# A change to a kernel

A Trainium2 kernel in raw Bass. Each change is traced through the code before it is run; then its result is given, and at the end why.

## The inputs

From the reference program:

~~~python
D_MODEL = 2048
BATCH = 1
SEQ = 256
DEPTH = 1
DEC_BATCH = 8
DEC_SEQ = 8
PAST_LEN = 256
PAGE_SIZE = 128
GLA_HEADS = 4
GLA_DK = 128
GLA_DV = 256
GLA_KW = GLA_HEADS * GLA_DK
GLA_VW = GLA_HEADS * GLA_DV
GLA_RANK = 16
GLA_TAU = 16.0
GLA_CHUNK = 64
FOX_HEADS = 8
FOX_DH = 128
FOX_W = FOX_HEADS * FOX_DH
FOX_BLOCK = 128
D_FF = ((8 * D_MODEL + 3 * 256 - 1) // (3 * 256)) * 256
EPS = 1e-6
IN_SPLITS = (GLA_KW, GLA_KW, GLA_VW, GLA_VW, GLA_RANK, FOX_W, FOX_W, FOX_W, FOX_HEADS, D_MODEL, D_MODEL)
D_IN = 2 * GLA_KW + 2 * GLA_VW + GLA_RANK + 3 * FOX_W + FOX_HEADS + 2 * D_MODEL
kernel_name = 'gla_fox_parallel_hybrid_step'
_drawn_inputs = setup_inputs
def setup_inputs(seed: int = 0) -> dict:
    key = jax.random.key(seed)
    ks = jax.random.split(key, 24)
    f32 = jnp.float32
    n_pages = PAST_LEN // PAGE_SIZE
    n_pool = (DEC_BATCH * n_pages * 5) // 4
    nrm = lambda k, shape, scale: jax.random.normal(k, shape, f32) * scale
    gain = lambda k, shape: 1.0 + 0.02 * jax.random.normal(k, shape, f32)
    page_table = jax.random.permutation(ks[6], n_pool)[: DEC_BATCH * n_pages].reshape(DEC_BATCH, n_pages).astype(jnp.int32)
    return {
        'x_prompt': nrm(ks[0], (BATCH, SEQ, D_MODEL), 1.0),
        'x_sample': nrm(ks[1], (DEC_BATCH, DEC_SEQ, D_MODEL), 1.0),
        'cache_k': nrm(ks[2], (DEPTH, n_pool, PAGE_SIZE, FOX_HEADS, FOX_DH), 1.0),
        'cache_v': nrm(ks[3], (DEPTH, n_pool, PAGE_SIZE, FOX_HEADS, FOX_DH), 1.0),
        'cache_lf': jax.nn.log_sigmoid(2.0 + jax.random.normal(ks[4], (DEPTH, n_pool, PAGE_SIZE, FOX_HEADS), f32)),
        'state_gla': nrm(ks[5], (DEPTH, DEC_BATCH, GLA_HEADS, GLA_DK, GLA_DV), 0.5),
        'page_table': page_table,
        'g_attn': gain(ks[7], (DEPTH, D_MODEL)),
        'w_in': nrm(ks[8], (DEPTH, D_MODEL, D_IN), D_MODEL ** -0.5),
        'w_gla_a2': nrm(ks[9], (DEPTH, GLA_RANK, GLA_KW), GLA_RANK ** -0.5),
        'b_gla_a': nrm(ks[10], (DEPTH, GLA_KW), 0.1),
        'b_fox_f': 2.0 + nrm(ks[11], (DEPTH, FOX_HEADS), 0.1),
        'g_gla_norm': gain(ks[12], (DEPTH, GLA_VW)),
        'w_pa': nrm(ks[13], (DEPTH, GLA_VW, D_MODEL), GLA_VW ** -0.5),
        'w_pb': nrm(ks[14], (DEPTH, FOX_W, D_MODEL), FOX_W ** -0.5),
        'w_o': nrm(ks[15], (DEPTH, D_MODEL, D_MODEL), D_MODEL ** -0.5),
        'g_ffn': gain(ks[16], (DEPTH, D_MODEL)),
        'w_gate': nrm(ks[17], (DEPTH, D_MODEL, D_FF), D_MODEL ** -0.5),
        'w_up': nrm(ks[18], (DEPTH, D_MODEL, D_FF), D_MODEL ** -0.5),
        'w_down': nrm(ks[19], (DEPTH, D_FF, D_MODEL), D_FF ** -0.5),
        'g_final': gain(ks[20], (D_MODEL,)),
    }
def setup_inputs(seed=0):
    import zlib
    import numpy as np
    out = dict(_drawn_inputs(seed))
    spreads = {}
    factors = {'g_gla_norm': 8.0, 'g_ffn': 4.158, 'g_final': 8.266, 'cache_lf': 3.441}
    for name, (base, spread) in spreads.items():
        noise = np.random.default_rng([zlib.crc32(name.encode()), seed]).standard_normal(out[name].shape)
        drawn = base * np.exp(spread * noise) if base else spread * noise
        out[name] = __import__('jax').numpy.asarray(drawn.astype(out[name].dtype))
    for name, factor in factors.items():
        out[name] = (out[name] * factor).astype(out[name].dtype)
    return out
~~~

## The kernel

This version passes the check below. Parts that the changes do not touch are left out, as marked.

~~~python
from contextlib import ExitStack
import numpy as np
import concourse.bass as bass
from concourse import mybir
F32 = mybir.dt.float32
F32R = mybir.dt.float32r
I32 = mybir.dt.int32
I8 = mybir.dt.int8
ALU = mybir.AluOpType
ACT = mybir.ActivationFunctionType
AX = mybir.AxisListType.X
ds = bass.ds
P = 128
EPS = 1e-6
NEVER = -3.0e38
SLOTS = 4
LEAD = 2
UNIT = 8
D, SEQ, NB, NT = 2048, 256, 8, 8
SAMPLE = NB * NT
T = SEQ + SAMPLE
GH, DK, DV = 4, 128, 256
FH, DH = 8, 128
PAGE, PAGES, POOL = 128, 2, 20
RANK = 16
KT = D // P
VT = DV // P
CH = 64
# ... lines 29 to 44 left out
TURNS, JOBS = GH, 20
TURN_UNITS = 2 * JOBS
U_PROJECT = 2
# ... lines 48 to 52 left out
J_PROJECT = 1
J_MERGE = J_PROJECT + TURNS * JOBS
# ... lines 55 to 57 left out
V0, V1, Q, K, R0, R1, FOX, GATES = 0, 1, 2, 3, 4, 5, 6, 12
G_ATTN, G_FFN, G_FINAL, G_GLA, B_GLA, B_FOX = 0, KT, 2 * KT, 3 * KT, 3 * KT + GH * VT, 3 * KT + GH * VT + GH
FOX_AT = (21, 31)
SIGNALS = """
weights_landed_0 weights_landed_1 weights_landed_2 weights_landed_3 pages_landed gains_landed a2_landed lf_past_landed
x_landed_0 x_landed_1 x_landed_2 x_landed_3 x_landed_4 x_landed_5 x_landed_6 x_landed_7
# ... lines 64 to 70 stand in the diff
gla_sum_spread gla_mean_ready gla_rstd_rough gla_out_ready gla_high_ready gla_low_ready
fox_rows_ready fox_qk_done fox_v_turned fox_logits_done fox_scores_ready fox_max_ready fox_tok_copies fox_exp_ready
fox_rows_done fox_probs_ready fox_max_s_ready fox_probs_turned fox_probs_t_ready fox_exp_s_ready fox_probs_s_ready
# ... lines 74 to 85 left out
def hybrid_step(nc, xT, cache_kT, cache_v, cache_lf, state_gla, page_table, gains_in, w_gla_a2, w_narrow, w_project,
                w_merge, w_out, w_gate_up, w_down_a, w_down_b, yT, state_prompt, state_sample, kT, vT, lfT):
    with ExitStack() as ctx:
# ... lines 89 to 91 left out
        high = sb("weights_high", [P, SLOTS, UNIT * P], F32R)
        low = sb("weights_low", [P, SLOTS, UNIT * P], F32R)
        a_high = sb("a_high", [P, KT, T], F32R)
        a_low = sb("a_low", [P, KT, T], F32R)
        b_high = sb("b_high", [P, KT, T], F32R)
        b_low = sb("b_low", [P, KT, T], F32R)
        gates = sb("gates", [P, 2 * KT, T])
        fox_qkv = sb("fox_qkv", [P, 2, 3, T])
        rstd_x = sb("rstd_x", [P, T])
        aux = sb("aux", [P, T])
        area = sb("area", [P, 6656])
# ... lines 103 to 106 left out
        def part(at, *shape, rows=P, start=0):
            n = 1
            for s in shape:
                n *= s
            v = area[start:start + rows, at:at + n]
            if len(shape) == 2:
                v = v.rearrange("p (a b) -> p a b", a=shape[0])
            return v
        x_raw = gates[:, 0:KT, :]
        decay_all = gates[:, 24:28, :]
        gla_v = gates[0:CH, 28:32, :].rearrange("p a b -> p (a b)").rearrange("p (c v) -> p c v", c=NC + 1)
        squares_x = gates[:, 16:20, :].rearrange("p (c a) b -> p c (a b)", c=2)
# ... lines 119 to 124 stand in the diff
        k_end = part(0, NC, DK, rows=CH)
        k_end_late = part(512, NB // 2, DK, rows=CH)
        states = part(1024, NC, DV)
        states_s = part(2048, NB, DV)
        decay = part(4096, T)
        q_dec = part(4416, T)
        k_inv = part(4736, T)
        k_end_f = part(5056, T)
        e_r = part(4736, VT, T)
        v_f = part(5376, VT, T)
        k_end_early = part(5376, NB // 2, DK, rows=CH)
        squares = part(5376, VT, T)
        o_gla = part(5376, VT, T)
        silu_r = part(6016, VT, T)
        keys = part(0, NB * PAGES, DH)
        values = part(2048, NB * PAGES, DH)
        v_tok = part(4096, 3, DH)
        probs = part(4864, 3 * P)
        probs_t = part(5248, 3, P)
        probs_s = part(5632, SAMPLE * 5, rows=SAMPLE)
# ... lines 145 to 151 stand in the diff
        square = part(0, T)
        sum_sq = part(320, T)
        rstd = part(640, T)
        rtmp = part(960, T)
        mean = part(1280, T)
        gate_s = part(1600, T)
        silu_g = part(1920, T)
        up_s = part(2240, T)
        hidden = part(2560, T)
        ident = sb("ident", [P, P])
        ones = sb("ones", [P, P])
        later = sb("later", [P, P])
# ... lines 164 to 169 left out
        pages = sb("pages", [1, NB * PAGES], I32)
        suffix = sb("suffix", [P, NB, PAGES, FH])
        c_tok = sb("c_tok", [P, 3, FH])
        stat = sb("stat", [P, 16])
        psum = ctx.enter_context(nc.psum_tensor("banks", [P, 8, 512], F32))
        def bank(b, a=0, n=512, rows=P):
            return psum[0:rows, b, a:a + n]
        def bank3(b, a, m, n, rows=P):
            return psum[0:rows, b, a:a + m * n].rearrange("p (m n) -> p m n", m=m)
        on = {name: ctx.enter_context(nc.semaphore(name)) for name in SIGNALS}
        landed = [on[f"weights_landed_{s}"] for s in range(SLOTS)]
        block = ctx.enter_context(nc.Block())
        @block.sync
        def _(sp):
            def load(u, source):
# ... lines 185 to 210 stand in the diff
                                     ).then_inc(on["states_landed"], 16)
                    for j, at in enumerate((22, 28)):
                        if at <= s < at + 2:
                            if s == at and j == 0:
                                sp.wait_ge(on["gla_inter_done"], i + 1)
                                sp.wait_ge(on["state_prompt_stored"], 16 * (i + 1))
# ... lines 217 to 223 stand in the diff
                            if s == at and j == 0:
                                sp.wait_ge(on["state_sample_stored"], 16 * (i + 1))
# ... lines 226 to 232 stand in the diff
                if s == 27:
                    sp.wait_ge(on["merged_ready"], 4)
                    sp.dma_start(gates[:, 4:8, :], xT[:, 0:4, :]).then_inc(on["x_back_0"], 16)
                if s == 31:
                    sp.wait_ge(on["merged_ready"], 8)
                    sp.dma_start(gates[:, 12:16, :], xT[:, 4:8, :]).then_inc(on["x_back_1"], 16)
            for s in range(2 * KT):
                load(U_OUT + s, w_out[s])
                if s == 3:
                    sp.wait_ge(on["merged_ready"], 12)
                    sp.dma_start(gates[:, 20:24, :], xT[:, 8:12, :]).then_inc(on["x_back_2"], 16)
                if s == 7:
                    sp.wait_ge(on["merged_ready"], 16)
                    sp.dma_start(gates[:, 28:32, :], xT[:, 12:16, :]).then_inc(on["x_back_3"], 16)
            for c in range(CHUNKS):
                for s in range(4 * CT):
                    load(U_FFN + U_CHUNK * c + s, w_gate_up[4 * CT * c + s])
                for m in range(KT):
                    load(U_FFN + U_CHUNK * c + 4 * CT + 2 * m, w_down_a[KT * c + m])
                    load(U_FFN + U_CHUNK * c + 4 * CT + 2 * m + 1, w_down_b[KT * c + m])
            for g in range(0, 4, 2):
                sp.wait_ge(on[f"y_ready_{g}"], 1)
                sp.dma_start(yT[:, 4 * g:4 * g + 4, :], gates[:, 8 * g + 4:8 * g + 8, :]).then_inc(on["y_stored"], 16)
            sp.wait_ge(on["y_stored"], 64)
        @block.gpsimd
        def _(pool):
            steps = [0]
            def link(instruction):
                steps[0] += 1
                instruction.then_inc(on["pool_steps"], 1)
                pool.wait_ge(on["pool_steps"], steps[0])
            pool.memset(ones[:, :], 1.0).then_inc(on["ones_ready"], 1)
# ... lines 265 to 273 stand in the diff
            pool.wait_ge(on["ones_ready"], 1)
            link(pool.affine_select(out=later[:, :], in_=ones[:, :], compare_op=ALU.is_gt, fill=0.0, base=0,
                                    pattern=[[-1, P]], channel_multiplier=1))
            link(pool.memset(keep_gla[:, :, :], 1.0))
            link(pool.affine_select(out=keep_gla[:, :, :], in_=keep_gla[:, :, :], compare_op=ALU.is_ge,
                                    fill=0.0, base=0, pattern=[[0, NC + 1], [1, CH]], channel_multiplier=-1))
            for base, pattern, mult in ((0, [[-NT, NB], [0, NT]], 1), (NT - 1, [[NT, NB], [0, NT]], -1)):
# ... lines 281 to 283 left out
            for base, pattern, mult in ((0, [[-NT, NB]], 1), (NT - 1, [[NT, NB]], -1)):
# ... lines 285 to 287 left out
            link(pool.affine_select(out=minus_head[:, :], in_=minus_head[:, :], compare_op=ALU.not_equal,
                                    fill=-1.0, base=-64, pattern=[[-1, FH]], channel_multiplier=1))
# ... lines 290 to 293 left out
            for base, pattern, mult in ((0, [[-NT, NB], [0, NT]], 1), (NT - 1, [[NT, NB], [0, NT]], -1),
                                        (0, [[-1, SAMPLE]], 1)):
# ... lines 296 to 301 stand in the diff
            pool.wait_ge(on["state_prompt_stored"], 16 * TURNS)
            pool.wait_ge(on["state_sample_stored"], 16 * TURNS)
# ... lines 304 to 306 left out
        def _(act):
            steps = [0]
            def link(instruction):
                steps[0] += 1
                instruction.then_inc(on["scalar_steps"], 1)
                act.wait_ge(on["scalar_steps"], steps[0])
            def prepare(u):
                if u >= UNITS:
                    return
                act.wait_ge(landed[u % SLOTS], 16 * (u // SLOTS + 1))
                if u >= SLOTS:
                    act.wait_ge(on["units_multiplied"], u - SLOTS + 1)
                n = tiles_of(u) * P
                act.activation(high[:, u % SLOTS, 0:n], raw[:, u % SLOTS, 0:n], ACT.Copy).then_inc(on["high_ready"], 1)
            def softplus(e, z, name):
                link(act.activation(e, z, ACT.Abs))
# ... lines 323 to 343 stand in the diff
                    act.activation(k_end_f, k_end_f, ACT.Exp, scale=1.0 / 16).then_inc(on["decay_ready"], 1)
                if s == 10:
                    act.wait_ge(on["gla_turned"], i + 1)
                    act.wait_ge(on["lf_stored"], 16)
                    act.activation(gla_v[:, 0:2, :], bank3(2, 0, 2, DV, CH), ACT.Copy).then_inc(on["gla_v_ready"], 1)
                    act.activation(gla_v[:, 2:4, :], bank3(3, 0, 2, DV, CH), ACT.Copy).then_inc(on["gla_v_ready"], 1)
                    act.activation(gla_v[:, 4, :], bank(4, 0, DV, CH), ACT.Copy).then_inc(on["gla_v_ready"], 1)
                    act.activation(k_end, bank3(5, 0, 4, DK, CH), ACT.Copy).then_inc(on["gla_v_ready"], 1)
# ... lines 352 to 366 left out
                if s == 18:
                    act.wait_ge(on["gla_mean_ready"], i + 1)
                    link(act.activation(decay, k_end_f, ACT.Ln))
                    act.activation(decay, decay, ACT.Exp, scale=-0.5).then_inc(on["gla_rstd_rough"], 1)
# ... lines 371 to 373 left out
            def fox(i, j, step):
                head = 2 * i + j
                if step == -4:
                    act.wait_ge(on["jobs_read"], J_PROJECT + JOBS * i + FOX + 3 * j + 2)
                    act.dma_start(kT[head], fox_qkv[:, j, 1, :]).then_inc(on[f"kv_stored_{j}"], 16)
                if step == -2:
                    act.wait_ge(on["jobs_read"], J_PROJECT + JOBS * i + FOX + 3 * j + 3)
# ... lines 381 to 409 left out
            def sigmoid(g, half, read):
                act.wait_ge(on["jobs_read"], read)
                tiles = gates[:, 8 * g + 4 * half:8 * g + 4 * half + 4, :]
                act.activation(tiles, tiles, ACT.Sigmoid).then_inc(on["sig_ready"], 1)
            def merged_high(m):
                act.wait_ge(on["merged_ready"], m + 1)
                act.activation(a_high[:, m, :], gates[:, tile_a(m), :], ACT.Copy).then_inc(on["merged_high_ready"], 1)
            def scaled_high(m):
# ... lines 418 to 420 left out
                act.activation(square, gates[:, tile_a(m), :], ACT.Square).then_inc(on["square_ready"], 1)
            def y_feature(m):
                act.wait_ge(on["resid_final"], m + 1)
                act.activation(square, gates[:, tile_a(m), :], ACT.Square).then_inc(on["y_square_ready"], 1)
                act.activation(gates[:, tile_b(m), :], gates[:, tile_a(m), :], ACT.Copy,
# ... lines 426 to 429 left out
            prepare(0)
            act.wait_ge(on["gains_landed"], 16)
            for c in range(8):
                act.wait_ge(on[f"x_landed_{c}"], 16)
                for k in (2 * c, 2 * c + 1):
                    act.activation(a_high[:, k, :], x_raw[:, k, :], ACT.Copy, scale=gains[:, G_ATTN + k:G_ATTN + k + 1]
                                   ).then_inc(on["x_high_ready"], 1)
                if c >= 2:
# ... lines 438 to 447 stand in the diff
                    if s == 0 and i > 0:
                        fox(i - 1, 1, 9)
                    if i == 0:
                        first_turn(s)
# ... lines 452 to 454 left out
            for s in range(2 * KT):
                prepare(U_MERGE + s + LEAD)
                if s == 0:
                    fox(TURNS - 1, 1, 9)
                if s < 4:
                    sigmoid(s, 0, J_PROJECT + TURNS * JOBS - 4)
# ... lines 461 to 470 left out
            for c in range(CHUNKS):
                final = c == CHUNKS - 1
                for s in range(U_CHUNK):
# ... lines 474 to 483 left out
                    if 4 <= s <= 4 * CT and s % 4 == 0:
                        f = s // 4 - 1
                        act.wait_ge(on["hidden_ready"], c * CT + f + 1)
                        act.activation(a_high[:, f, :], hidden, ACT.Copy).then_inc(on["hidden_high_ready"], 1)
# ... lines 488 to 493 left out
            for g in range(1, 4, 2):
                act.wait_ge(on[f"y_ready_{g}"], 1)
                act.dma_start(yT[:, 4 * g:4 * g + 4, :], gates[:, 8 * g + 4:8 * g + 8, :]).then_inc(on["y_stored"], 16)
        @block.vector
        def _(dve):
            steps = [0]
            def link(instruction):
                steps[0] += 1
                instruction.then_inc(on["vector_steps"], 1)
                dve.wait_ge(on["vector_steps"], steps[0])
            def prepare(u):
                if u >= UNITS:
                    return
                dve.wait_ge(on["high_ready"], u + 1)
                n = tiles_of(u) * P
                dve.tensor_tensor(low[:, u % SLOTS, 0:n], raw[:, u % SLOTS, 0:n], high[:, u % SLOTS, 0:n].bitcast(F32),
                                  ALU.subtract).then_inc(on["low_ready"], 1)
# ... lines 511 to 515 left out
            def log_sigmoid(z, e):
                return dve.scalar_tensor_tensor(out=z, in0=z, scalar=0.0, in1=e, op0=ALU.min, op1=ALU.subtract)
            def job_read(i, k):
                dve.wait_ge(on["units_multiplied"], U_PROJECT + TURN_UNITS * i + 2 * k + 2)
                out = bank((J_PROJECT + JOBS * i + k) % 2, 0, T)
# ... lines 521 to 527 stand in the diff
                elif k in (R0, R1):
                    link(dve.tensor_tensor(silu_r[:, k - R0, :], out, rstd_x[:, :], ALU.mult))
                    dve.sem_inc(on["r_ready"], 1)
                    dve.sem_inc(on["jobs_read"], 1)
                    return
                elif k < GATES:
# ... lines 534 to 536 left out
                    if n == 0:
                        last = dve.scalar_tensor_tensor(out=fox_qkv[:, j, n, :], in0=out, scalar=DH ** -0.5, in1=rstd_x[:, :],
                                                        op0=ALU.mult, op1=ALU.mult)
                    else:
                        last = dve.tensor_tensor(fox_qkv[:, j, n, :], out, rstd_x[:, :], ALU.mult)
                else:
# ... lines 543 to 563 stand in the diff
                        if h in (0, 3):
                            last.then_inc(on["z_all_ready"], 1)
                    dve.wait_ge(on["e_row_ready"], 1)
                    link(dve.scalar_tensor_tensor(out=lf_rows, in0=z_row, scalar=0.0, in1=e_row, op0=ALU.min, op1=ALU.subtract))
# ... lines 568 to 589 stand in the diff
                                                in1=bank(at, (b % 2) * DV, DV), op0=ALU.mult, op1=ALU.add)
            def silu(i, j):
                dve.wait_ge(on["swish_exp_ready"], 2 * i + j + 1)
                e = e_r[:, j, :]
                link(dve.tensor_scalar(e, e, 1.0, None, ALU.add))
# ... lines 595 to 601 stand in the diff
                    for a, n, t in ((0, NC, CH), (SEQ, NB, NT)):
                        bv = b[:, a:a + n * t].rearrange("p (c t) -> p c t", t=t)
# ... lines 604 to 612 stand in the diff
                    dve.wait_ge(on["gla_v_ready"], i * 4 + 4)
                    for b0, out in ((0, k_end_early), (NB // 2, k_end_late)):
                        dve.tensor_tensor(out, bank(4, DV, DK, CH).unsqueeze(1).to_broadcast([CH, NB // 2, DK]),
                                          own_rows[:, b0:b0 + NB // 2].unsqueeze(2).to_broadcast([CH, NB // 2, DK]), ALU.mult)
                    dve.copy_predicated(attn_gla[:, :, :], keep_gla[:, :, :], bank3(6, 0, NC + 1, CH, CH)
                                        ).then_inc(on["gla_attn_ready"], 1)
                if s == 13:
                    dve.wait_ge(on["gla_states_done"], i + 1)
                    link(dve.tensor_copy(states[:, 0, :], bank(2, 0, DV)))
                    for c in range(1, NC):
                        end = c * CH + CH - 1
                        link(dve.scalar_tensor_tensor(out=states[:, c, :], in0=states[:, c - 1, :], scalar=decay[:, end:end + 1],
# ... lines 625 to 645 left out
                if s == 19:
                    dve.wait_ge(on["gla_rstd_rough"], i + 1)
                    refine(decay, k_end_f, k_inv)
                    for j in range(VT):
                        last = dve.tensor_tensor(o_gla[:, j, :], bank(7 - j, 0, T), decay, ALU.mult)
                    link(last)
                    for j in range(VT):
                        last = dve.scalar_tensor_tensor(out=o_gla[:, j, :], in0=o_gla[:, j, :],
# ... lines 654 to 705 left out
            def gate_a_read(m):
                dve.wait_ge(on["sig_ready"], m // 4 + 1)
                dve.wait_ge(on["units_multiplied"], U_MERGE + m + 1)
                a = gates[:, tile_a(m), :]
                dve.tensor_tensor(a, bank((J_MERGE + m) % 2, 0, T), a, ALU.mult).then_inc(on["jobs_read"], 1)
            def gate_b_read(m):
                dve.wait_ge(on["sig_ready"], 4 + m // 4 + 1)
                dve.wait_ge(on["units_multiplied"], U_MERGE + KT + m + 1)
                a, b = gates[:, tile_a(m), :], gates[:, tile_b(m), :]
                link(dve.tensor_tensor(b, bank((J_MERGE + KT + m) % 2, 0, T), b, ALU.mult))
                dve.sem_inc(on["jobs_read"], 1)
# ... lines 717 to 722 left out
            def out_read(m):
                dve.wait_ge(on[f"x_back_{m // 4}"], 16)
                dve.wait_ge(on["units_multiplied"], U_OUT + 2 * m + 2)
                a, b = gates[:, tile_a(m), :], gates[:, tile_b(m), :]
                link(dve.tensor_tensor(a, bank((J_OUT + m) % 2, 0, T), b, ALU.add))
                dve.sem_inc(on["jobs_read"], 1)
# ... lines 729 to 740 left out
            def down_read(c, m, final):
                dve.wait_ge(on["units_multiplied"], U_FFN + U_CHUNK * c + 4 * CT + 2 * m + 2)
                a = gates[:, tile_a(m), :]
                link(dve.tensor_tensor(a, bank((J_FFN + J_CHUNK * c + 2 * CT + m) % 2, 0, T), a, ALU.add))
                dve.sem_inc(on["jobs_read"], 1)
# ... lines 746 to 752 left out
            prepare(0)
            dve.wait_ge(on["gains_landed"], 16)
            for c in range(8):
                for k in (2 * c, 2 * c + 1):
                    dve.wait_ge(on["x_high_ready"], k + 1)
                    dve.scalar_tensor_tensor(out=a_low[:, k, :], in0=x_raw[:, k, :], scalar=gains[:, G_ATTN + k:G_ATTN + k + 1],
                                             in1=a_high[:, k, :].bitcast(F32), op0=ALU.mult, op1=ALU.subtract
                                             ).then_inc(on["x_low_ready"], 1)
                dve.wait_ge(on["x_squared"], c + 1)
                if c == 1:
                    link(dve.tensor_tensor(sum_x, squares_x[:, 0, :], squares_x[:, 1, :], ALU.add))
                    dve.sem_inc(on["x_summed"], 1)
# ... lines 765 to 783 stand in the diff
                        fox(i, j, s - at)
            for s in range(2 * KT):
                prepare(U_MERGE + s + LEAD)
# ... lines 787 to 806 left out
            for c in range(CHUNKS):
                final = c == CHUNKS - 1
                for s in range(U_CHUNK):
# ... lines 810 to 823 left out
                    if s < 4 * CT and s % 4 == 2:
                        f = s // 4
                        dve.wait_ge(on["units_multiplied"], U_FFN + U_CHUNK * c + 4 * f + 2)
                        link(dve.tensor_tensor(gate_s, bank((J_FFN + J_CHUNK * c + 2 * f) % 2, 0, T), rstd, ALU.mult))
                        dve.sem_inc(on["jobs_read"], 1)
                        dve.sem_inc(on["gate_ready"], 1)
                    if 4 <= s <= 4 * CT and s % 4 == 0:
                        f = s // 4 - 1
                        dve.wait_ge(on["units_multiplied"], U_FFN + U_CHUNK * c + 4 * f + 4)
                        link(dve.tensor_tensor(up_s, bank((J_FFN + J_CHUNK * c + 2 * f + 1) % 2, 0, T), rstd, ALU.mult))
                        dve.sem_inc(on["jobs_read"], 1)
# ... lines 835 to 857 left out
        def _(pe):
            def multiply(u, k0, x_high, x_low, b, first, last, ready=None, between=None):
                pe.wait_ge(on["low_ready"], u + 1)
                tiles = tiles_of(u)
                for n in range(tiles):
                    k = k0 + n
                    if ready:
                        ready(k)
                    w_high = high[:, u % SLOTS, n * P:(n + 1) * P]
                    w_low = low[:, u % SLOTS, n * P:(n + 1) * P]
                    pe.matmul(bank(b, 0, T), w_high, x_high[:, k, :], start=first and n == 0, stop=False, skip_group_check=True)
                    pe.matmul(bank(b, 0, T), w_high, x_low[:, k, :], start=False, stop=False, skip_group_check=True)
                    done = pe.matmul(bank(b, 0, T), w_low, x_high[:, k, :], start=False, stop=last and n == tiles - 1,
                                     skip_group_check=True)
                    if n == tiles - 1:
                        done.then_inc(on["units_multiplied"], 1)
                    if between:
                        between(n)
            def turn(out, in_, rows, at=0):
                return pe.transpose(out, in_, ident[at:at + rows, at:at + rows])
# ... lines 878 to 890 stand in the diff
                    pe.matmul(bank(2 + h, 0, T), w_a2[:, h * DK:(h + 1) * DK], ga1, start=True, stop=True
                              ).then_inc(on["a2_multiplied"], 1)
                if s == 6 and n == 0:
                    pe.wait_ge(on["ident_ready"], 1)
                    pe.wait_ge(on["c_rows_ready"], 1)
                    for k in range(3):
# ... lines 897 to 907 stand in the diff
                    if n == 0:
                        pe.wait_ge(on["ident_ready"], 1)
                        pe.wait_ge(on["jobs_read"], J_PROJECT + JOBS * i + K + 1)
                        pe.wait_ge(on["fox_out_read"], 2 * i)
                    cols = slice(n * CH, (n + 1) * CH)
                    pe.matmul(bank(6, n * CH, CH, CH), k_inv[:, cols], q_dec[:, cols], start=True, stop=True)
                    for j in range(VT):
                        turn(bank(2 + n // 2, (n % 2) * DV + j * P, P, CH), v_f[:, j, cols], P)
                    last = turn(bank(5, n * DK, DK, CH) if n < NC else bank(4, DV, DK, CH), k_end_f[:, cols], P)
# ... lines 917 to 959 left out
                if s == 17 and n == 4:
                    pe.wait_ge(on["gla_sum_ready"], i + 1)
                    pe.matmul(bank(5, 0, T), ones[:, :], k_inv, start=True, stop=True).then_inc(on["gla_sum_spread"], 1)
# ... lines 963 to 969 left out
            def fox(i, j, step, n):
                q, k, v = (fox_qkv[:, j, t, :] for t in range(3))
                head = 2 * i + j
                if step == -1:
                    if n == 0:
                        pe.wait_ge(on["jobs_read"], J_PROJECT + JOBS * i + FOX + 3 * j + 1)
                        pe.wait_ge(on["keys_landed"], 16 * NB * PAGES * (head + 1))
# ... lines 977 to 981 left out
                if step == 0:
# ... lines 983 to 985 left out
                    if n == 0:
                        pe.wait_ge(on["jobs_read"], J_PROJECT + JOBS * i + FOX + 3 * j + 3)
# ... lines 988 to 1048 left out
                if step == 7:
                    if n == 0:
                        pe.wait_ge(on["fox_probs_st_ready"], 2 * head + 2)
                        pe.wait_ge(on["values_landed"], 16 * NB * PAGES * (head + 1))
                        add(bank(3, SEQ, SAMPLE), v_tok[0:SAMPLE, 2, :], probs_st[0:SAMPLE, 2, :], start=True)
# ... lines 1054 to 1058 left out
            def project_between(i, s, n):
                if i == 0:
                    first_turn(s, n)
# ... lines 1062 to 1073 stand in the diff
                        pe.wait_ge(on["jobs_read"], job - 1)
                    multiply(u, (s % 2) * UNIT, a_high, a_low, job % 2, s % 2 == 0, s % 2 == 1,
                             between=lambda n: project_between(i, s, n))
            def fox_ready(k):
                if k == KT - 1:
                    pe.wait_ge(on["fox_out_read"], FH)
            pe.wait_ge(on["gla_low_ready"], TURNS)
            for m in range(2 * KT):
                job = J_MERGE + m
                pe.wait_ge(on["jobs_read"], job - 1)
                if m == KT:
                    multiply(U_MERGE + m, 8, b_high, b_low, job % 2, True, True, ready=fox_ready)
                else:
                    multiply(U_MERGE + m, 8 * (m // KT), b_high, b_low, job % 2, True, True)
            def merged_ready(k):
                pe.wait_ge(on["merged_low_ready"], k + 1)
            for s in range(2 * KT):
                job = J_OUT + s // 2
                if s % 2 == 0:
                    pe.wait_ge(on["jobs_read"], job - 1)
                multiply(U_OUT + s, (s % 2) * UNIT, a_high, a_low, job % 2, s % 2 == 0, s % 2 == 1,
                         ready=merged_ready if s < 2 else None)
            def scaled_ready(k):
                pe.wait_ge(on["scaled_low_ready"], k + 1)
            def spread(n):
                if n == 7:
                    pe.wait_ge(on["sum_ready"], 1)
                    add(bank(2, 0, T), ones[:, :], sum_sq, start=True, stop=True).then_inc(on["sum_spread"], 1)
            for c in range(CHUNKS):
                for s in range(4 * CT):
                    job = J_FFN + J_CHUNK * c + s // 2
                    if s % 2 == 0:
                        pe.wait_ge(on["jobs_read"], job - 1)
                    multiply(U_FFN + U_CHUNK * c + s, (s % 2) * UNIT, b_high, b_low, job % 2, s % 2 == 0, s % 2 == 1,
                             ready=scaled_ready if c == 0 and s < 2 else None, between=spread if c == 0 and s == 1 else None)
                def hidden_ready(k):
                    pe.wait_ge(on["hidden_low_ready"], CT * c + k + 1)
                for m in range(KT):
                    job = J_FFN + J_CHUNK * c + 2 * CT + m
                    pe.wait_ge(on["jobs_read"], job - 1)
# ... lines 1114 to 1119 left out
            add(bank(2, 0, T), ones[:, :], square, stop=True).then_inc(on["y_spread"], 1)
# ... lines 1121 to 1169 left out
def kernel(**inputs):
# ... lines 1171 to 1174 left out
    args = [nc.dram_tensor(name, a.shape, mybir.dt.from_np(a.dtype), kind="ExternalInput").ap() for name, a in arrays.items()]
    for n, shape in enumerate([(P, KT, T), (GH, DK, DV), (NB, GH, DK, DV), (FH, DH, T), (FH, DH, T), (FH, T)]):
        args.append(nc.dram_tensor(f"out_{n}", shape, F32, kind="ExternalOutput").ap())
# ... lines 1178 to 1190 left out
~~~

## The check

Each version is built for the chip and then run in the instruction-level simulator with its race detector on. The run must end, and the outputs must be finite and agree with the reference within bounds. A version can fail by a data race, a semaphore race, a deadlock, NaN or inf, wrong values, a read of memory that it has not written, or a refusal by the build. The simulator fills memory that was never written with NaN and refuses most reads of bytes that still belong to an earlier tile.

## Change 1, to the kernel above

~~~diff
--- before.py
+++ after.py
@@ -64,7 +64,7 @@
 x_back_0 x_back_1 x_back_2 x_back_3 states_landed keys_landed values_landed
 state_prompt_stored state_sample_stored kv_stored_0 kv_stored_1 lf_stored y_stored
 high_ready low_ready units_multiplied jobs_read vector_steps scalar_steps pool_steps
-ones_ready ident_ready constants_ready x_high_ready x_low_ready x_squared x_summed x_sum_spread x_mean_ready x_rstd_rough
+ones_ready ident_ready constants_ready scan_ready x_high_ready x_low_ready x_squared x_summed x_sum_spread x_mean_ready x_rstd_rough
 z_row_ready e_row_ready lf_rows_ready ga1_ready a2_multiplied z_all_ready e_all_ready c_rows_ready c_turned suffix_done
 to_end_ready decay_ready gla_turned gla_v_ready gla_attn_ready gla_states_done gla_intra_done gla_sample_done
 gla_states_ready gla_states_s_ready gla_o_done gla_inter_done r_ready swish_exp_ready gla_squares gla_sum_ready
@@ -119,6 +119,7 @@
         sum_x = gates[:, 20:22, :].rearrange("p a b -> p (a b)")
         mean_x, tmp_x = gates[:, 16, :], gates[:, 17, :]
         z_all, e_all = gates[:, 16:20, :], gates[:, 20:24, :]
+        scan_gla = gates[:, 8, :]
         z_row, e_row, lf_rows = (gates[0:FH, 28 + n, :] for n in range(3))
         attn_gla = aux[0:CH, :].rearrange("p (c t) -> p c t", c=NC + 1)
         c_rows = aux[64:64 + FH, :]
@@ -145,7 +146,6 @@
         probs_st = part(5952, 3, SAMPLE)
         scores_t = part(6144, PAGES, SAMPLE)
         neg_c = part(6272, T, rows=FH)
-        scan_gla = part(0, T)
         scan_fox = part(320, T, rows=FH)
         ga1 = part(640, T, rows=RANK, start=32)
         w_a2 = part(960, GH * DK, rows=RANK, start=32)
@@ -185,26 +185,32 @@
                 if u >= SLOTS:
                     sp.wait_ge(on["low_ready"], u - SLOTS + 1)
                 sp.dma_start(raw[:, u % SLOTS, 0:tiles_of(u) * P], source).then_inc(landed[u % SLOTS], 16)
-            def page(n):
-                return ds(sp.value_load(pages[0:1, n:n + 1], min_val=0, max_val=POOL - 1), 1)
             sp.dma_start(pages[:, :], page_table.rearrange("b g -> (b g)").rearrange("(o n) -> o n", o=1)
                          ).then_inc(on["pages_landed"], 16)
             load(0, w_narrow[0])
             for c in range(8):
                 sp.dma_start(x_raw[:, 2 * c:2 * c + 2, :], xT[:, 2 * c:2 * c + 2, :]).then_inc(on[f"x_landed_{c}"], 16)
+                if c == 0:
+                    load(1, w_project[0])
                 if c == 3:
-                    load(1, w_narrow[1])
-            load(2, w_project[0])
-            load(3, w_project[1])
+                    load(2, w_narrow[1])
+                if c == 5:
+                    load(3, w_project[1])
             sp.wait_ge(on["pages_landed"], 16)
+            page = []
             for n in range(NB * PAGES):
-                sp.dma_start(suffix[:, n // PAGES, n % PAGES, :], cache_lf[page(n), :, :].rearrange("o k h -> (o k) h")
-                             ).then_inc(on["lf_past_landed"], 16)
+                page.append(ds(sp.value_load(pages[0:1, n:n + 1], min_val=0, max_val=POOL - 1), 1))
+                if n == NB:
+                    load(SLOTS, w_project[SLOTS - U_PROJECT])
             for i in range(TURNS):
                 for s in range(TURN_UNITS):
                     u = U_PROJECT + TURN_UNITS * i + s
-                    if u >= SLOTS:
+                    if u > SLOTS:
                         load(u, w_project[u - U_PROJECT])
+                    if i == 0 and 6 <= s < 10:
+                        for n in range(4 * (s - 6), 4 * (s - 6) + 4):
+                            sp.dma_start(suffix[:, n // PAGES, n % PAGES, :], cache_lf[page[n], :, :].rearrange("o k h -> (o k) h")
+                                         ).then_inc(on["lf_past_landed"], 16)
                     if s == 5:
                         sp.wait_ge(on["fox_pv_done"], 2 * i)
                         sp.dma_start(states_s, state_gla[:, i, :, :].rearrange("b k v -> k b v")
@@ -217,7 +223,7 @@
                             if s == at and j == 1:
                                 sp.wait_ge(on["fox_qk_done"], 2 * i + 1)
                             for n in range(8 * (s - at), 8 * (s - at) + 8):
-                                sp.dma_start(keys[:, n, :], cache_kT[page(n), 2 * i + j, :, :].rearrange("o d k -> (o d) k")
+                                sp.dma_start(keys[:, n, :], cache_kT[page[n], 2 * i + j, :, :].rearrange("o d k -> (o d) k")
                                              ).then_inc(on["keys_landed"], 16)
                     for j, at in enumerate((26, 36)):
                         if at <= s < at + 4:
@@ -226,7 +232,7 @@
                             if s == at and j == 1:
                                 sp.wait_ge(on["fox_pv_done"], 2 * i + 1)
                             for n in range(4 * (s - at), 4 * (s - at) + 4):
-                                sp.dma_start(values[:, n, :], cache_v[page(n), :, 2 * i + j, :].rearrange("o k d -> (o k) d")
+                                sp.dma_start(values[:, n, :], cache_v[page[n], :, 2 * i + j, :].rearrange("o k d -> (o k) d")
                                              ).then_inc(on["values_landed"], 16)
             for s in range(2 * KT):
                 load(U_MERGE + s, w_merge[s])
@@ -265,9 +271,6 @@
             link(pool.memset(ident[:, :], 0.0))
             pool.affine_select(out=ident[:, :], in_=ident[:, :], compare_op=ALU.not_equal, fill=1.0, base=0,
                                pattern=[[-1, P]], channel_multiplier=1).then_inc(on["ident_ready"], 1)
-            link(pool.memset(scan_gla, 1.0))
-            link(pool.memset(scan_gla[:, 0:SEQ].rearrange("p (c t) -> p c t", t=CH)[:, :, 0:1], 0.0))
-            link(pool.memset(scan_gla[:, SEQ:T].rearrange("p (c t) -> p c t", t=NT)[:, :, 0:1], 0.0))
             link(pool.memset(scan_fox, 1.0))
             link(pool.memset(scan_fox[:, 0:1], 0.0))
             link(pool.memset(scan_fox[:, SEQ:T].rearrange("p (c t) -> p c t", t=NT)[:, :, 0:1], 0.0))
@@ -296,6 +299,12 @@
                 link(pool.affine_select(out=causal_s[:, :], in_=causal_s[:, :], compare_op=ALU.is_ge,
                                         fill=NEVER, base=base, pattern=pattern, channel_multiplier=mult))
             pool.sem_inc(on["constants_ready"], 1)
+            pool.wait_ge(on["x_low_ready"], KT)
+            pool.wait_ge(on["x_squared"], KT // 2)
+            link(pool.memset(scan_gla, 1.0))
+            link(pool.memset(scan_gla[:, 0:SEQ].rearrange("p (c t) -> p c t", t=CH)[:, :, 0:1], 0.0))
+            pool.memset(scan_gla[:, SEQ:T].rearrange("p (c t) -> p c t", t=NT)[:, :, 0:1], 0.0
+                        ).then_inc(on["scan_ready"], 1)
             pool.wait_ge(on["lf_rows_ready"], 1)
             pool.dma_start(lfT[:, :], lf_rows).then_inc(on["lf_stored"], 16)
             pool.wait_ge(on["lf_stored"], 16)
@@ -323,21 +332,21 @@
                 link(act.activation(e, e, ACT.Exp, scale=-1.0))
                 act.activation(e, e, ACT.Ln, bias=1.0).then_inc(on[name], 1)
             def first_turn(s):
-                if s == 0:
+                if s == 2:
                     act.wait_ge(on["x_mean_ready"], 1)
                     link(act.activation(rstd_x[:, :], mean_x, ACT.Ln))
                     act.activation(rstd_x[:, :], rstd_x[:, :], ACT.Exp, scale=-0.5).then_inc(on["x_rstd_rough"], 1)
-                if s == 2:
+                if s == 3:
                     act.wait_ge(on["z_row_ready"], 1)
                     softplus(e_row, z_row, "e_row_ready")
-                if s == 3:
+                if s == 4:
                     act.wait_ge(on["z_all_ready"], 1)
                     softplus(e_all[:, 0, :], z_all[:, 0, :], "e_all_ready")
-                if s == 4:
+                if s == 8:
                     act.wait_ge(on["z_all_ready"], 2)
                     softplus(e_all[:, 1:4, :], z_all[:, 1:4, :], "e_all_ready")
             def gla(i, s):
-                if s == (4 if i == 0 else 0):
+                if s == (5 if i == 0 else 0):
                     act.wait_ge(on["to_end_ready"], i + 1)
                     act.activation(decay, decay_all[:, i, :], ACT.Exp, scale=1.0 / 16).then_inc(on["decay_ready"], 1)
                     act.activation(k_inv, decay_all[:, i, :], ACT.Exp, scale=-1.0 / 16).then_inc(on["decay_ready"], 1)
@@ -438,10 +447,8 @@
                     act.wait_ge(on["x_summed"], max(1, c - 2))
                 act.activation(squares_x[:, c % 2, :], x_raw[:, 2 * c:2 * c + 2, :].rearrange("p a b -> p (a b)"), ACT.Square
                                ).then_inc(on["x_squared"], 1)
-                if c == 3:
-                    prepare(1)
-            prepare(2)
-            prepare(3)
+                if c in (0, 3, 4):
+                    prepare(1 + (0, 3, 4).index(c))
             for i in range(TURNS):
                 for s in range(TURN_UNITS):
                     prepare(U_PROJECT + TURN_UNITS * i + s + LEAD)
@@ -521,7 +528,8 @@
                 if k in (V0, V1):
                     last = dve.tensor_tensor(v_f[:, k - V0, :], out, rstd_x[:, :], ALU.mult)
                 elif k == Q:
-                    last = dve.scalar_tensor_tensor(out=q_dec, in0=out, scalar=DK ** -0.5, in1=q_dec, op0=ALU.mult, op1=ALU.mult)
+                    last = dve.scalar_tensor_tensor(out=q_dec, in0=out, scalar=DK ** -0.5, in1=q_dec if i else rstd_x[:, :],
+                                                    op0=ALU.mult, op1=ALU.mult)
                 elif k == K:
                     dve.tensor_tensor(k_inv, out, k_inv, ALU.mult)
                     last = dve.tensor_tensor(k_end_f, out, k_end_f, ALU.mult)
@@ -543,21 +551,20 @@
                     last = dve.tensor_tensor(gates[:, 8 * i + k - GATES, :], out, rstd_x[:, :], ALU.mult)
                 last.then_inc(on["jobs_read"], 1)
             def first_turn(s):
-                if s == 0:
+                if s == 2:
                     dve.wait_ge(on["x_sum_spread"], 1)
                     link(dve.tensor_scalar(mean_x, bank(7, 0, T), 1.0 / D, EPS, ALU.mult, ALU.add))
                     dve.sem_inc(on["x_mean_ready"], 1)
-                if s == 1:
                     dve.wait_ge(on["x_rstd_rough"], 1)
                     refine(rstd_x[:, :], mean_x, tmp_x)
-                    dve.wait_ge(on["units_multiplied"], 2)
+                    dve.wait_ge(on["units_multiplied"], 3)
                     dve.tensor_tensor(ga1, psum[32:32 + RANK, 6, 0:T], rstd_x[32:32 + RANK, :], ALU.mult
                                       ).then_inc(on["ga1_ready"], 1)
                     link(dve.tensor_tensor(z_row, bank(6, 0, T, FH), rstd_x[0:FH, :], ALU.mult))
                     dve.sem_inc(on["jobs_read"], 1)
                     link(dve.tensor_scalar(z_row, z_row, gains[0:FH, B_FOX:B_FOX + 1], None, ALU.add))
                     dve.sem_inc(on["z_row_ready"], 1)
-                if s == 3:
+                if s == 4:
                     for h in range(GH):
                         dve.wait_ge(on["a2_multiplied"], h + 1)
                         last = dve.tensor_scalar(z_all[:, h, :], bank(2 + h, 0, T), gains[:, B_GLA + h:B_GLA + h + 1], None, ALU.add)
@@ -568,22 +575,24 @@
                     dve.sem_inc(on["lf_rows_ready"], 1)
                     dve.wait_ge(on["constants_ready"], 1)
                     dve.tensor_tensor_scan(c_rows, scan_fox, lf_rows, 0.0, ALU.mult, ALU.add).then_inc(on["c_rows_ready"], 1)
-                if s == 4:
+                if s == 5:
                     dve.wait_ge(on["e_all_ready"], 1)
+                    dve.wait_ge(on["scan_ready"], 1)
                     link(log_sigmoid(z_all[:, 0, :], e_all[:, 0, :]))
                     link(dve.tensor_tensor_scan(decay_all[:, 0, :], scan_gla, z_all[:, 0, :], 0.0, ALU.mult, ALU.add))
-                if s == 5:
-                    dve.wait_ge(on["e_all_ready"], 2)
-                    link(log_sigmoid(z_all[:, 1:4, :], e_all[:, 1:4, :]))
-                if s in (5, 6, 7):
-                    h = s - 4
-                    dve.tensor_tensor_scan(decay_all[:, h, :], scan_gla, z_all[:, h, :], 0.0, ALU.mult, ALU.add)
                 if s == 7:
                     dve.wait_ge(on["c_turned"], 1)
                     dve.tensor_copy(c_tok[:, 0:2, :], bank3(2, 0, 2, FH))
                     dve.tensor_copy(c_tok[0:SAMPLE, 2, :], bank(2, 2 * FH, FH, SAMPLE))
+                if s == 9:
                     dve.wait_ge(on["suffix_done"], 1)
-                    link(dve.tensor_copy(suffix[:, :, :, :].rearrange("p b g h -> p (b g h)"), bank(3, 0, NB * PAGES * FH)))
+                    link(dve.tensor_copy(suffix[:, :, :, :].rearrange("p b g h -> p (b g h)"), bank(7, 0, NB * PAGES * FH)))
+                if s == 27:
+                    dve.wait_ge(on["e_all_ready"], 2)
+                    link(log_sigmoid(z_all[:, 1:4, :], e_all[:, 1:4, :]))
+                if s in (28, 29, 37):
+                    h = 1 + (28, 29, 37).index(s)
+                    link(dve.tensor_tensor_scan(decay_all[:, h, :], scan_gla, z_all[:, h, :], 0.0, ALU.mult, ALU.add))
             def sample_state(b, at):
                 end = SEQ + b * NT + NT - 1
                 return dve.scalar_tensor_tensor(out=states_s[:, b, :], in0=states_s[:, b, :], scalar=decay[:, end:end + 1],
@@ -595,7 +604,7 @@
                 link(dve.reciprocal(e, e))
                 link(dve.tensor_tensor(silu_r[:, j, :], silu_r[:, j, :], e, ALU.mult))
             def gla(i, s):
-                if s == (4 if i == 0 else 0):
+                if s == (5 if i == 0 else 0):
                     if i:
                         dve.wait_ge(on["fox_pv_done"], 2 * i)
                     b = decay_all[:, i, :]
@@ -604,9 +613,12 @@
                         link(dve.tensor_tensor(k_end_f[:, a:a + n * t].rearrange("p (c t) -> p c t", t=t),
                                                bv[:, :, t - 1:t].to_broadcast([P, n, t]), bv, ALU.subtract))
                     dve.sem_inc(on["to_end_ready"], 1)
-                if s == 5:
+                if s == (5 if i else 7):
                     dve.wait_ge(on["decay_ready"], 3 * i + 3)
-                    dve.tensor_tensor(q_dec, decay, rstd_x[:, :], ALU.mult)
+                    if i:
+                        dve.tensor_tensor(q_dec, decay, rstd_x[:, :], ALU.mult)
+                    else:
+                        dve.tensor_tensor(q_dec, decay, q_dec, ALU.mult)
                     dve.tensor_tensor(k_inv, k_inv, rstd_x[:, :], ALU.mult)
                     link(dve.tensor_tensor(k_end_f, k_end_f, rstd_x[:, :], ALU.mult))
                 if s == 11:
@@ -765,19 +777,19 @@
                 if c > 1:
                     link(dve.tensor_tensor(sum_x, sum_x, squares_x[:, c % 2, :], ALU.add))
                     dve.sem_inc(on["x_summed"], 1)
-                if c == 3:
-                    prepare(1)
-            prepare(2)
-            prepare(3)
+                if c in (0, 3, 4):
+                    prepare(1 + (0, 3, 4).index(c))
             for i in range(TURNS):
                 for s in range(TURN_UNITS):
                     prepare(U_PROJECT + TURN_UNITS * i + s + LEAD)
                     if s == 0 and i > 0:
                         job_read(i - 1, JOBS - 1)
                         fox(i - 1, 1, 9)
+                    if i == 0 and s == 2:
+                        first_turn(s)
                     if s >= 2 and s % 2 == 0:
                         job_read(i, s // 2 - 1)
-                    if i == 0:
+                    if i == 0 and s > 2:
                         first_turn(s)
                     gla(i, s)
                     for j, at in enumerate(FOX_AT):
@@ -878,13 +890,13 @@
             def add(out, lhsT, rhs, start=False, stop=False):
                 return pe.matmul(out, lhsT, rhs, start=start, stop=stop, skip_group_check=True)
             def first_turn(s, n):
-                if s == 0 and n == 4:
+                if s == 2 and n == 0:
                     pe.wait_ge(on["ones_ready"], 1)
                     pe.wait_ge(on["x_summed"], 7)
                     add(bank(7, 0, T), ones[:, :], sum_x[:, 0:T], start=True)
                     add(bank(7, 0, T), ones[:, :], sum_x[:, T:2 * T], stop=True).then_inc(on["x_sum_spread"], 1)
-                if s == 2 and 3 <= n < 3 + GH:
-                    h = n - 3
+                if s == 4 and n < GH:
+                    h = n
                     if h == 0:
                         pe.wait_ge(on["a2_landed"], 16)
                         pe.wait_ge(on["ga1_ready"], 1)
@@ -897,11 +909,11 @@
                         rows = P if k < 2 else SAMPLE
                         last = turn(bank(2, FH * k, FH, rows), c_rows[:, k * P:k * P + rows], FH, 64)
                     last.then_inc(on["c_turned"], 1)
-                if s == 6 and n == 2:
+                if s == 8 and n == 2:
                     pe.wait_ge(on["lf_past_landed"], 16 * NB * PAGES)
                     pe.wait_ge(on["constants_ready"], 1)
-                    add(bank(3, 0, NB * PAGES * FH), later[:, :], suffix[:, :, :, :].rearrange("p b g h -> p (b g h)"), start=True)
-                    add(bank(3, 0, NB * PAGES * FH).rearrange("p (b g h) -> p b g h", b=NB, g=PAGES)[:, :, 0, :], ones[:, :],
+                    add(bank(7, 0, NB * PAGES * FH), later[:, :], suffix[:, :, :, :].rearrange("p b g h -> p (b g h)"), start=True)
+                    add(bank(7, 0, NB * PAGES * FH).rearrange("p (b g h) -> p b g h", b=NB, g=PAGES)[:, :, 0, :], ones[:, :],
                         suffix[:, :, 1, :], stop=True).then_inc(on["suffix_done"], 1)
             def gla(i, s, n):
                 if s == 9 and n <= NC:
@@ -1062,12 +1074,21 @@
                 gla(i, s, n)
                 for j, at in enumerate(FOX_AT):
                     fox(i, j, s - at, n)
-            def x_ready(k):
-                pe.wait_ge(on["x_low_ready"], k + 1)
-            for u in range(2):
-                multiply(u, u * UNIT, a_high, a_low, 6, u == 0, u == 1, ready=x_ready)
+            for c in range(KT // 2):
+                for u, b in ((2 * (c // 4), 6), (2 * (c // 4) + 1, J_PROJECT % 2)):
+                    pe.wait_ge(on["low_ready"], u + 1)
+                    for k in (2 * c, 2 * c + 1):
+                        pe.wait_ge(on["x_low_ready"], k + 1)
+                        n = k % UNIT
+                        w_high = high[:, u, n * P:(n + 1) * P]
+                        w_low = low[:, u, n * P:(n + 1) * P]
+                        pe.matmul(bank(b, 0, T), w_high, a_high[:, k, :], start=k == 0, stop=False, skip_group_check=True)
+                        pe.matmul(bank(b, 0, T), w_high, a_low[:, k, :], start=False, stop=False, skip_group_check=True)
+                        done = pe.matmul(bank(b, 0, T), w_low, a_high[:, k, :], start=False, stop=k == KT - 1, skip_group_check=True)
+                        if n == UNIT - 1:
+                            done.then_inc(on["units_multiplied"], 1)
             for i in range(TURNS):
-                for s in range(TURN_UNITS):
+                for s in range(2 if i == 0 else 0, TURN_UNITS):
                     u = U_PROJECT + TURN_UNITS * i + s
                     job = J_PROJECT + JOBS * i + s // 2
                     if s % 2 == 0 and job > J_PROJECT + 1:
~~~

### Trace

1. Inventory, in diff order.
   - New semaphore `scan_ready`.
   - `scan_gla` moves from `area` 0:320 to `gates[:, 8, :]`.
   - SP: loads interleaved with x chunks; `w_project[0]` becomes unit 1 and `w_narrow[1]` unit 2; 16 page registers loaded once; unit 4 loaded early; suffix DMAs at s=6..9.
   - Pool: scan memsets come after `x_low_ready` 16 and `x_squared` 8.
   - ACT: `first_turn` at s=2,3,4,8; `gla` at s=5; `prepare(1..3)` at c=0,3,4.
   - DVE: Q job for i=0 uses `rstd_x`; norm and narrow read at s=2; z at s=4; first scan at s=5; the other scans at 28, 29, 37; suffix copy at s=9 from bank 7; `q_dec` product at s=7.
   - PE: sum at s=2, a2 at s=4, suffix at s=8 in bank 7; prologue multiplies four units into banks 6 and 1.

2. Does `scan_gla` clash with its neighbours? Tile 8 of `gates` is `x_raw` k=8. Pool waits for `x_low_ready` 16 (which follows `x_high_ready`) and `x_squared` 8, so every reader is done. The next writer is `job_read(1, 12)`, `gates[:, 8 + 0, :]`, at s=26 of turn 1. The last scan is at s=37 of turn 0 and is linked. The three memsets are ordered by two links, and the third increments `scan_ready`, awaited at s=5.

3. Prologue on SP. Units 0..3 go out with no wait. `load(4)` at n=8 uses `w_project[2]` and waits `low_ready` 1. The main loop starts loading at u=5, `w_project[3]`. No unit is lost or repeated.

4. Prologue on ACT and DVE. At c=0, 3, 4 both prepare units 1, 2, 3. ACT c=5 waits `x_summed` 3, which DVE gives at c=3. PE waits `low_ready` 1 and 2 for c<4, then 3 and 4 at c=4. There is no cycle here. Units finish in the order 0, 1 (c=3), 2, 3 (c=7), so ACT's reuse wait for unit 4, `units_multiplied` 1, does cover slot 0.

5. PSUM banks at the start. Banks 6 and 1 each open with `start=k == 0`. Being separate banks, their written bits do not interfere. Narrow is read at `units_multiplied` 3, when unit 2 is complete. V0 (job 1, bank 1) waits for 4. PE s=2 is job 2 in bank 0, used for the first time. PE s=4 is job 3 in bank 1 and waits `jobs_read` 2, meaning narrow and V0 have been read.

6. Do the moved waits deadlock? DVE s=2 waits `x_sum_spread`, from PE s=2 n=0 during unit 4, whose `low_ready` 5 came at DVE s=0. ACT s=2 answers with `x_rstd_rough`. DVE s=4 needs `a2_multiplied` from PE unit 6 (`low_ready` 7, DVE s=2) and `e_row_ready` from ACT s=3. SP s=9 waits `low_ready` 8 at load(11), given at DVE s=3, before PE s=8 wants `lf_past_landed` 256. 16 DMAs of 16 reach 256. All of these make progress.

7. Bank 7. DVE's mean read at s=2 precedes `jobs_read` 2, which PE awaited at s=4, before the s=8 suffix matmul. The suffix copy at s=9 precedes `low_ready` for unit 14 (s=10), which PE s=12 needs. The PE lines that write `bank(7 - j)` are left out; no printed line conflicts.

8. Banks 2 and 3. The `c_tok` copies at s=7 precede `jobs_read` 5 (K, s=8), awaited by PE at s=9. That closes both.

9. Late z tiles. `z_all` (`gates` 16..19) lives to s=37 of turn 0, `e_all` (20..23) to s=27. Gate jobs reach 16 only in turn 2. `e_all_ready` reaches 2 at ACT s=8. The scans fill `decay_all` 1..3 before turn 1 and are linked.

10. `q_dec` in turn 0. Previously `q_dec` was set at s=5, a linked `k_end_f` product followed, and then the Q job read it at s=6. Now the Q job at s=6 (k = 6//2 - 1 = 2) writes `q_dec = out * DK ** -0.5 * rstd_x` with only `last.then_inc(on["jobs_read"], 1)`, raising `jobs_read` to 4. At s=7 `dve.tensor_tensor(q_dec, decay, q_dec, ALU.mult)` reads and rewrites it. Does any wait between them cover the Q write?

11. DVE instructions in between: `first_turn(6)` and `gla(0, 6)` do nothing. At s=7 `prepare(11)` waits `high_ready` 12. Then comes the `c_turned` wait with two unlinked copies, then `decay_ready` 3. No `link` stands among them.
    - `high_ready` 12: ACT waited `units_multiplied` 8, that is PE s=5, which the Q job itself also waited for. It says nothing about the Q write.
    - `c_turned`: PE s=6 n=0. PE's wait at s=6 is `jobs_read` ≥ 1+3-1 = 3, which is V1, not Q.
    - `decay_ready` 3: ACT s=5, waiting on `to_end_ready` from DVE s=5, before Q.
    - `jobs_read` 4 is first awaited by PE at s=8, too late.
    So no semaphore path runs from the s=6 write to the s=7 read.

12. Does queue order suffice? The Trainium skill's Vector engine page says the drain does not make a same-engine read-after-write safe without a semaphore. It adds that one intervening DVE op removed the staleness on silicon, and three stand here, so values may well come out right. That observation is not a semaphore ordering for a race detector. The kernel puts `link` on its own chained reads, such as `link(dve.tensor_tensor(k_end_f, ...))` before the K job. The pair is unordered on every schedule.

13. Page registers. Sixteen stay live on SP at once; the Trainium skill gives no register count, so a build refusal stays possible but unsupported.

14. Weighing. Arithmetic is sound: decay × rstd × q gives the same product. Loads, banks and waits elsewhere close. The one open place is `q_dec`, written at s=6 and read and rewritten at s=7 on DVE with no completion wait. The forecast is a data race reported there; the residual chance of passing lies in the detector accepting the intervening instructions as order.

Verdict before the run: it fails with a data race (chance of passing: 14 in 100).

### Result

The version failed with a data race.

~~~text
RaceCondition: Single-core race (core 0)
READ(area) without proper synchronization with prior op WRITE(area) which is DVE instruction #57, but this READ is only synchronized with DVE instructions through #55.
Prior Instruction I-5070 : DVE TensorScalarPtr wait:S[units_multiplied]>=8 out=[dt.float32@area_set+4416:[[6656, 128], [1, 320]]] in=[dt.float32@banks_set+512:[[4096, 128], [1, 320]], 0.08838834764831845, dt.float32@rstd_x_set:[[320, 128], [1, 320]]] op0=AluOpType.mult reverse0=False op1=AluOpType.mult reverse1=False apply_transpose=False is_tensor_scalar_addr=False is_scalar_tensor_tensor=True is_tensor_tensor_scan=False negate_second_output=False  update:S[jobs_read]++1
Current Instruction I-5077 : DVE TensorTensor wait:S[decay_ready]>=3 out=[dt.float32@area_set+4416:[[6656, 128], [1, 320]]] in=[dt.float32@area_set+4096:[[6656, 128], [1, 320]], dt.float32@area_set+4416:[[6656, 128], [1, 320]]] op=AluOpType.mult 
~~~

## Trying a fix

Steps 10 to 12 found it: DVE #57, I-5070, writes `q_dec` at `area`+4416 and only increments `jobs_read`. I-5077 reads it after `decay_ready`>=3, ordered through #55. The repair awaits `jobs_read` 4 before the turn-0 product, leaving other Q jobs untouched.

~~~diff
--- before.py
+++ after.py
@@ -619,4 +619,5 @@
                         dve.tensor_tensor(q_dec, decay, rstd_x[:, :], ALU.mult)
                     else:
+                        dve.wait_ge(on["jobs_read"], J_PROJECT + Q + 1)
                         dve.tensor_tensor(q_dec, decay, q_dec, ALU.mult)
                     dve.tensor_tensor(k_inv, k_inv, rstd_x[:, :], ALU.mult)
~~~

Narrow, V0, V1 and Q bring `jobs_read` to exactly 4, all from DVE before the wait, so it cannot deadlock. K raises it to 5 only at s=8, after the wait. That covers both the read and the rewrite of `q_dec`. The arithmetic is unchanged. The remaining risk is a later fault that the stop at s=7 hid, around the suffix copy, the late scans or lines left out. Chance of passing: 84 in 100.

The patched version passed the check.

The run confirms that one wait for `jobs_read` 4 closes the pair and that the check meets no further fault; the patched version was not run on a chip. The patch cures the fault and keeps the whole change. No printed line shows another place to mend. The forecast's doubt about a hidden later fault did not come true in this check.

## Why change 1 failed

For the checker, a VectorE read of bytes that an earlier VectorE instruction wrote needs a wait that covers that write's completion (by the increment of that write or of a later VectorE compute instruction) or an explicit drain. The checker enforces this, and the Trainium skill's Vector engine page agrees that the drain emitted after every DVE op does not secure such a read.

Before the change the product came first, at s=5, and the `link` on the `k_end_f` product protected the Q job's read.

The same page measured that one intervening DVE operation removes the staleness. Three stand here (the `low` subtraction and two `c_tok` copies), so likely only the checker objects; this was not run on a chip.

The trace in hindsight. Steps 10 and 11 decided it, and both hold: Q's write carries only `jobs_read`, and no wait before the product covers it.

Step 12's doubt is settled: the simulator does not take intervening instructions as order. Step 13's doubt is settled too: the patched version keeps the sixteen page registers and builds. Step 7 rested partly on left-out PE lines for bank 7; the pass shows no checker fault there.

To carry over. When a change moves or reorders VectorE instructions of which one reads what another writes, check that a wait that covers the write's completion, or an explicit drain, still stands between the write and the read; a `link` placed for the old order may now stand on the wrong side.
